# A change to a kernel

A Trainium2 kernel in raw Bass. Each change is traced through the code before it is run; then its result is given, and at the end why.

## The inputs

From the reference program:

~~~python
D_MODEL = 1024
BATCH = 1
SEQ = 256
DEPTH = 1
GRID_W = 64
CTX_LEN = 256
HEAD_DIM = 64
NA_HEADS = 8
NA_WIN_R = 8
NA_WIN_C = 16
GQA_HEADS = 8
GQA_KV_HEADS = 2
Q_BLOCK = 128
ROPE_THETA = 10000.0
N_EXPERTS = 32
TOP_K = 4
D_FF = D_MODEL
SWIGLU_LIMIT = 7.0
SWIGLU_ALPHA = 1.702
EXPERT_BLOCK = 128
NORM_EPS = 1e-6
NA_WIDTH = NA_HEADS * HEAD_DIM
GQA_WIDTH = GQA_HEADS * HEAD_DIM
GQA_KV_WIDTH = GQA_KV_HEADS * HEAD_DIM
IN_SPLITS = (NA_WIDTH, NA_WIDTH, GQA_KV_WIDTH, GQA_KV_WIDTH, NA_WIDTH, GQA_WIDTH, D_MODEL, D_MODEL)
KV_COLS = 2 * NA_WIDTH + 2 * GQA_KV_WIDTH
IN_COLS = sum(IN_SPLITS)
CHUNK = 64
GLA_HEADS = 4
GLA_DK = 64
GLA_DV = 128
GLA_LOWRANK = 16
GLA_TAU = 16.0
FOX_HEADS = 8
FOX_HD = 64
D_FF_2 = 2816
CONV_W = 3
EPS = 1e-6
GLA_WIDTH = GLA_HEADS * GLA_DV
FOX_WIDTH = FOX_HEADS * FOX_HD
IN_COLS_2 = sum(IN_SPLITS_2)
IN_OFFSETS = tuple(int(v) for v in np.cumsum(IN_SPLITS_2)[:-1])
_drawn_inputs = setup_inputs
def setup_inputs(seed=0):
    out = dict(first_inputs(seed))
    for name, value in second_inputs(seed + 1).items():
        if name != "x":
            out[name + "_2"] = value
    return out
def setup_inputs(seed=0):
    import zlib
    import numpy as np
    out = dict(_drawn_inputs(seed))
    spreads = {}
    factors = {'g_post_ffn': 2.977,
     'rpb': 3.609,
     'g_qnorm': 4.543,
     'g_knorm': 4.834,
     'b_router': 2.822,
     'b_gu': 6.633,
     'b_dn': 8.0,
     'norm_mix_g_2': 3.873,
     'gla_alpha_b_2': 3.783,
     'gla_out_norm_g_2': 8.0,
     'fox_q_norm_g_2': 8.0,
     'fox_k_norm_g_2': 8.0,
     'gate_b_2': 3.987,
     'norm_ffn_g_2': 12.512,
     'conv_b_2': 17.303,
     'norm_final_g_2': 7.811}
    for name, (base, spread) in spreads.items():
        noise = np.random.default_rng([zlib.crc32(name.encode()), seed]).standard_normal(out[name].shape)
        drawn = base * np.exp(spread * noise) if base else spread * noise
        out[name] = __import__('jax').numpy.asarray(drawn.astype(out[name].dtype))
    for name, factor in factors.items():
        out[name] = (out[name] * factor).astype(out[name].dtype)
    return out
~~~

## The kernel

This version passes the check below. Parts that the changes do not touch are left out, as marked.

~~~python
from contextlib import ExitStack
import concourse.bass as bass
import numpy as np
from concourse import mybir
F32 = mybir.dt.float32
I32 = mybir.dt.int32
ALU = mybir.AluOpType
ACT = mybir.ActivationFunctionType
AX = mybir.AxisListType
P = 128
D = 1024
KD = D // P
# ... lines 13 to 16 left out
DH = 64
# ... lines 18 to 27 left out
RING = 6
# ... lines 29 to 103 left out
HEAD1 = 2 + 2 + 2 + 2
FIRST_PAIRS = 2
# ... lines 106 to 112 stand in the diff
N_STREAM2 = 10 + 2 + 2 + 11 + 6
FIRST_MOD = [0, 1, 4, 5]
# ... lines 115 to 119 left out
FOX_STEPS = 8
PARTS = list(range(11)) + [12, 13, 11] + [14, 15, 16, 17, 19, 18] + [20, 23, 21, 22]
MEANS = [0, 1, 2, 3, 4, 6, 5, 7, 8, 9, 10, 11]
def two_blocks(nc, A, out):
    with ExitStack() as ctx:
# ... lines 125 to 142 left out
        PB = [ctx.enter_context(nc.psum_tensor(f"proj{i}", [P, 512], F32)) for i in range(4)]
# ... lines 144 to 146 left out
        def region(at, *dims, parts=P):
            n = int(np.prod(dims))
            assert at + n <= ARENA
            v = arena[0:parts, at:at + n]
            if len(dims) == 2:
                v = v.rearrange("p (a b) -> p a b", b=dims[1])
            elif len(dims) == 3:
                v = v.rearrange("p (a b c) -> p a b c", b=dims[1], c=dims[2])
            return v
# ... lines 156 to 196 left out
        mergedT = region(4096, KD, T)
        gain1 = region(10240, D)
# ... lines 199 to 206 left out
        scaled_mix = region(7168, TT, 512)
# ... lines 208 to 322 left out
        landed = [sem(f"slot_landed{i}") for i in range(RING)]
# ... lines 324 to 337 left out
        bank_done = sem("bank_done")
# ... lines 339 to 374 left out
        merged_ready = sem("merged_ready")
# ... lines 376 to 383 left out
        part_sq = sem("half_token_squares_ready")
# ... lines 385 to 398 left out
        y_weights = sem("pair_and_output_weight_sums_ready")
        y_tokens = sem("pair_and_output_token_sums_ready")
        y_added = sem("pair_and_output_product_added")
# ... lines 402 to 404 left out
        half_copied = sem("pair_product_copied")
# ... lines 406 to 479 left out
        N1 = len(stream1)
        used1 = [None] * 21
        for n, at in enumerate(FIRST_MOD):
            used1[at] = (mod_slots, n + 1)
        for at, used in zip(IN_SLOT, ((bank_done, 4), (bank_done, 6), (half_done, 7), (half_done, 14),
                                      (bank_done, HEAD1))):
            used1[at] = used
        for n, at in enumerate(GATE_SLOT):
            used1[at] = (gate_done, 4 * n + 4 if n < 2 else WHOLE_GATES + 7 * (n - 1))
        for n, at in enumerate(MOD_SLOT):
# ... lines 490 to 497 stand in the diff
        last1 = [max(n for n in range(N1) if n % RING == s) for s in range(RING)]
        stream2 = [A["stream2"][n] for n in range(N_STREAM2)]
# ... lines 500 to 512 left out
        def slot(n, *dims):
            v = ring[:, n % RING, 0:int(np.prod(dims))]
            return v.rearrange("p (k c) -> p k c", c=dims[1])
# ... lines 516 to 543 left out
        def pair_weight(g, k_half, h):
            return slot(PAIR_SLOTS[g][h], KD, 512)[:, 4 * k_half:4 * k_half + 4, :]
        def up_half(bank_):
            return bank_[:, 0:T].rearrange("p (c t) -> p c t", c=2)
        def up_block(n, k_half, j):
            W = slot(UP0 + n, KD, 512).rearrange("p k (c j f) -> p k c j f", c=2, j=2)
# ... lines 550 to 555 stand in the diff
        def early_weight(q, k_half, h):
            return slot(GATE_SLOT[2 + q], KD, 512)[:, 4 * k_half:4 * k_half + 4, 256 * h:256 * h + 256]
# ... lines 558 to 578 left out
        def half_of(h):
            return slice(512 * h, 512 * h + 512)
# ... lines 581 to 584 left out
        def _(sp):
            def load(n):
                if n >= RING:
                    sp.wait_ge(*used1[n - RING])
                size = int(np.prod(shape1[n])) // (2 if n == IN_SLOT[1] else 1)
                sp.dma_start(ring[:, n % RING, 0:size], stream1[n][:, 0:size]).then_inc(landed[n % RING], 16)
# ... lines 591 to 594 left out
            sp.dma_start(xtok[:], A["xtok"]).then_inc(x_in, 16)
            sp.dma_start(ctok, A["ctxtok"]).then_inc(ctx_in, 16)
# ... lines 597 to 600 left out
            def first_turn(s):
                if s:
                    sp.wait_ge(landed[s], landed_before[s])
                sp.dma_start(wheel(s), part_of(slice(0, 1), s)).then_inc(landed[s] if s else first_landed, 16)
            def second_turn(s):
                sp.wait_ge(landed[s], LANDED_FIRST)
                sp.dma_start(wheel(RING + s), part_of(slice(1, 2), s)).then_inc(landed[s], 16)
            first_turn(2)
            for s, part_ in ((1, 4), (2, 5)):
                sp.wait_ge(*used1[last1[s]])
                first_turn(part_)
            sp.wait_ge(pv_done, PAIRS)
# ... lines 613 to 623 stand in the diff
                sp.wait_ge(up_slot, RING + s - AHEAD + 1)
                second_turn(s)
            sp.wait_ge(route_dve, 5)
            n_items = sp.value_load(table[0:1, T_ITEMS:T_ITEMS + 1], min_val=NE, max_val=ITEMS - 1)
            n_turns = sp.value_load(table[0:1, T_TURNS:T_TURNS + 1], min_val=NE, max_val=NE + 1)
            def later_turn(g, place):
                e = sp.value_load(table[0:1, bass.ds(g + T_EXPERT, 1)], min_val=0, max_val=NE - 1)
                last = sp.snap(g * 16 + (LANDED_FIRST - 16))
                for s in range(RING):
# ... lines 633 to 636 left out
                    sp.wait_ge(up_slot, used)
                    sp.wait_ge(landed[s], last)
                    sp.dma_start(wheel(place_of(place, s)), part_of(bass.ds(e, 1), s)).then_inc(landed[s], 16)
# ... lines 640 to 647 left out
            for n in range(N2):
                if n < RING:
                    sp.wait_ge(up_slot, n_items * RING + (n + 1))
                else:
                    sp.wait_ge(*used2[n - RING])
                size = int(np.prod(shape2[n]))
                sp.dma_start(ring[:, n % RING, 0:size], stream2[n][:, 0:size]).then_inc(landed2[n % RING], 16)
            for tt in range(TT):
                for made, h in ((final_ready, LATE[tt]), (final_early, 1 - LATE[tt])):
                    sp.wait_ge(made, tt + 1)
# ... lines 658 to 669 left out
        def _(act):
            n_step = [0]
            def step(ins):
                n_step[0] += 1
                ins.then_inc(act_step, 1)
                act.wait_ge(act_step, n_step[0])
# ... lines 676 to 742 left out
            for tt in range(TT):
                act.wait_ge(heads_turned, tt + 1)
                nc.scalar.activation(qbT[:, tt], AS[tt][:, :].rearrange("p (a b) -> p a b", b=P), ACT.Copy,
                                     scale=DH ** -0.5).then_inc(heads_copied, 1)
# ... lines 747 to 777 left out
            for w in range(PAIRS):
# ... lines 779 to 787 left out
                if w < WHOLE_GATES:
                    act.wait_ge(gate_done, w + 1)
                    nc.scalar.activation(gates[:, w, :], PB[w % 2][:, 0:T], ACT.Tanh, scale=0.5).then_inc(gate_free, 1)
# ... lines 791 to 807 left out
            act.dma_start(gain1, mod_dram[0, :].partition_broadcast(P)).then_inc(gain1_in, 16)
# ... lines 809 to 811 left out
                act.dma_start(bgu[64 * n:64 * n + NE, :], A["b_gu"][:, n * D:n * D + D]).then_inc(bgu_in, 16)
# ... lines 813 to 825 stand in the diff
                act.wait_ge(mean_ready, MEANS.index(n) + 1)
                nc.scalar.activation(tok_r[:, n:n + 1], mean_ms[:, n:n + 1], ACT.Sqrt, bias=C("eps"))\
# ... lines 828 to 837 stand in the diff
            def copy_x_turned(c):
                act.wait_ge(x_turned, c + 1)
                nc.scalar.activation(hT[:, 4 * (c % 2):4 * (c % 2) + 4, tile_of(c // 2)],
# ... lines 841 to 848 stand in the diff
            copy_x_turned(0)
# ... lines 850 to 862 left out
            nc.scalar.activation(xg[:, 256:512], PB[0][:, 0:256], ACT.Copy).then_inc(xg_half, 1)
# ... lines 864 to 868 left out
            def expert_item(i, last=False):
# ... lines 870 to 873 left out
                nc.scalar.activation(esig, glu, ACT.Tanh, scale=0.5 * 1.702).then_inc(esig_ready, 1)
# ... lines 875 to 880 left out
                nc.scalar.activation(SelWT, PT[:, 0:T], ACT.Copy).then_inc(selwt_c, 1)
# ... lines 882 to 963 left out
            nc.scalar.activation(osq, og, ACT.Square).then_inc(gla_act, 1)
            pair_copy(1, 4, PB[0], fv[:, 1, :])
            act.wait_ge(gla_dve, 7)
            nc.scalar.activation(gla_ms, gla_ms, ACT.Sqrt, scale=1.0 / P, bias=C("eps")).then_inc(gla_act, 1)
# ... lines 968 to 970 left out
            def gate_tanh(g, h, dst, src):
                for c in range(2):
                    f = 4 * g + 2 * h + c
                    ins = nc.scalar.activation(dst[:, c, :], src[:, c, :], ACT.Tanh, scale=0.5,
                                               bias=half_gate_b[:, f:f + 1])
                return ins
            def gate_copies(g):
                first, _, third = gate_banks(g)
                for n, bank_, tt, h in ((1, first, 0, 0), (3, third, 1, 1), (4, first, 1, 0)):
# ... lines 980 to 988 stand in the diff
            def fox_tile_out(tt):
                act.wait_ge(pv_done, PAIRS + 4 * tt + 4)
                nc.scalar.activation(ofT[:, :, tt * P:tt * P + P], AO[:, :].rearrange("p (a b) -> p a b", b=P),
                                     ACT.Copy).then_inc(att_tile, 1)
            for w in range(FOX_STEPS):
                n = P * (w // 4 + 1)
                for j in range(2):
# ... lines 996 to 998 left out
                    nc.scalar.activation(Pm2[:, w % 2, j, 0:n], AS[j][:, 0:n], ACT.Exp,
# ... lines 1000 to 1006 stand in the diff
                if w == 7:
                    for tt in range(TT):
                        ev2(ogT[:, :, tt * P:tt * P + P], view=P)
# ... lines 1010 to 1016 left out
                nc.scalar.activation(PT2[:, w % 2, :, 0:n], PT[:, :].rearrange("p (a b) -> p a b", b=T)[:, :, 0:n],
                                     ACT.Copy).then_inc(fox_copied, 1)
# ... lines 1019 to 1028 left out
            def last_tap(s, j):
# ... lines 1030 to 1033 left out
                nc.scalar.activation(cv2[:, s % 2, j, :], up_raw[s % 2][:, 0, j, :], ACT.Identity,
                                     scale=col("conv_w", 2 * F2T + ft), bias=col("conv_b", ft)).then_inc(up_tap, 1)
            def gelu_parts(s):
                cv, ge = cv2[:, s % 2], ge2[:, s % 2]
                act.wait_ge(ffn_gate, 2 * s + 1)
                nc.scalar.activation(ge, cv, ACT.Square, scale=0.044715 ** 0.5).then_inc(ffn_act, 1)
# ... lines 1040 to 1061 left out
            def scale_early(tt):
# ... lines 1063 to 1065 left out
                nc.scalar.activation(final[:, tt, half_of(h)], final[:, tt, half_of(h)], ACT.Copy,
                                     scale=tok_r[:, 10 + tt:11 + tt]).then_inc(final_early, 1)
# ... lines 1068 to 1077 left out
        def _(dve):
            V = nc.vector
            n_step = [0]
            def step(ins):
                n_step[0] += 1
                ins.then_inc(dve_step, 1)
                dve.wait_ge(dve_step, n_step[0])
# ... lines 1085 to 1135 left out
            def mod_tile(m, j):
                n = MOD_SLOT[m]
                dve.wait_ge(landed[n % RING], 16 * (n // RING + 1))
                W = slot(n, 4, D)
# ... lines 1140 to 1310 left out
            def early_gate(w):
# ... lines 1312 to 1328 left out
                if w == 9:
                    V.tensor_tensor(tok_s3, h_block(0, 0), h_block(0, 1), ALU.subtract).then_inc(y_tokens, 1)
                    dve.wait_ge(y_tokens, 4 + 2)
                    V.tensor_tensor(tok_s4, h_block(1, 0), tok_s2, ALU.subtract).then_inc(y_tokens, 1)
# ... lines 1333 to 1354 left out
            def merge(B0, done, freed, freed0, ga, gb, dst, ready, between=None):
                for j in range(KD):
                    B = B0 + j
                    dve.wait_ge(done, B + 1)
# ... lines 1359 to 1361 left out
                    V.tensor_tensor(dst[:, j, :], ga(j), gb(j), ALU.add).then_inc(ready, 1)
                    if between is not None:
# ... lines 1364 to 1373 stand in the diff
            V.memset(POSI, 0.0)
            V.memset(WI, 0.0)
# ... lines 1376 to 1381 left out
            def token_mean(n):
                dve.wait_ge(part_sq, 1 + max(PARTS.index(2 * n), PARTS.index(2 * n + 1)))
# ... lines 1384 to 1421 left out
            def expert_one_hot(at):
                V.tensor_copy(OHb[0:NE, :], OH[:, at].to_broadcast([NE, CAP]))
# ... lines 1424 to 1440 stand in the diff
            top_logits(0)
            dve.wait_ge(x_turned, 4)
# ... lines 1443 to 1450 left out
            one_hot(0, slice(0, 1)).then_inc(sel_first, 1)
            dve.wait_ge(route_pe, 1)
            positions(1)
            one_hot(1, slice(0, 1)).then_inc(sel_ready, 1)
# ... lines 1455 to 1578 left out
            dve.wait_ge(part_sq, 11)
# ... lines 1580 to 1584 left out
            dve.wait_ge(part_sq, 14)
# ... lines 1586 to 1603 left out
            def pair_second_sum(g):
                dve.wait_ge(half_done, 14 + 7 * g + 1)
# ... lines 1606 to 1639 stand in the diff
            dve.wait_ge(gla_pe, 3)
            zf = Z[:, 512:528].rearrange("p (t h) -> p t h", h=NH)
# ... lines 1642 to 1675 left out
            for n in range(1, 3):
# ... lines 1677 to 1681 left out
                    step(ins)
# ... lines 1683 to 1689 stand in the diff
                f3 = fsq.rearrange("p t (h d) -> p (t h) d", d=DH)
# ... lines 1691 to 1735 left out
            def gate_sums_ahead(g):
# ... lines 1737 to 1739 left out
                V.tensor_tensor(gate_weight(g, 0, 1), gate_weight(g, 0, 1), gate_weight(g, 0, 0), ALU.subtract)\
# ... lines 1741 to 1747 stand in the diff
                dve.wait_ge(gate_done, GATES1 + 7 * g + 2)
# ... lines 1749 to 1755 stand in the diff
                first, _, third = gate_banks(g)
# ... lines 1757 to 1797 left out
            dve.wait_ge(gate_free, PAIRS + 2 * FOX_STEPS)
# ... lines 1799 to 1801 left out
            def output_weight_sums(j):
                k2 = slice(2 * (j % 2), 2 * (j % 2) + 2)
                if j < 2:
                    dve.wait_ge(landed2[12 % RING], land2(12))
                    dve.wait_ge(landed2[13 % RING], land2(13))
                    V.tensor_tensor(y_t[:, 0, k2], W22[:, k2], W12[:, k2], ALU.subtract).then_inc(y_weights, 1)
# ... lines 1808 to 1822 stand in the diff
                dve.wait_ge(bank_done2, Y0 + n)
                V.tensor_tensor(xtok[:, tt, half_of(h)], xtok[:, tt, half_of(h)], bank_[:, :], ALU.add)\
                 .then_inc(x_half if done else y_added, 1)
# ... lines 1826 to 1830 left out
            def normed_token(tt):
                token_mean(8 + tt)
                token_rstd(8 + tt)
                for h in range(2):
# ... lines 1835 to 1858 stand in the diff
                dve.wait_ge(actT_ready, j + 1)
# ... lines 1860 to 1862 left out
            def first_weight_sums(n):
                dve.wait_ge(landed2[(DN0 + n) % RING], land2(DN0 + n))
                W = down_pairs(n)
# ... lines 1866 to 1961 left out
            for n in range(6):
                W = down_pairs(n)
# ... lines 1964 to 1970 left out
            for n in range(6):
                W = down_pairs(n)
# ... lines 1973 to 1996 left out
        def _(pe):
# ... lines 1998 to 2025 left out
            def need(n):
                if state[0] is BANKS1:
                    pe.wait_ge(landed[n % RING], 16 * (n // RING + 1))
                else:
                    pe.wait_ge(landed2[n % RING], land2(n))
# ... lines 2031 to 2037 left out
            def tokens(W, src, tt, n=512, inside={}):
                pb = bank()
                for k in range(KD):
                    if k in inside:
                        inside[k]()
                    ins = mm(pb[:, 0:n], src[:, k, tt * P:tt * P + P], W[:, k, 0:n], start=k == 0, stop=k == KD - 1)
                ins.then_inc(state[1], 1)
            def mod_rows_of(half, slots_, pb):
                for m in slots_:
                    n = FIRST_MOD[2 * half + m]
                    need(n)
                    W = slot(n, 4, D)
# ... lines 2050 to 2293 left out
            halves = [(slice(CAP * b, CAP * b + CAP), slice(512 * b, 512 * b + 512)) for b in range(2)]
            def up_biases():
                for parts, feats in halves:
                    for n in range(2):
                        rows_ = slice(64 * n, 64 * n + 64)
# ... lines 2299 to 2313 stand in the diff
            turn_x(3)
            pe.wait_ge(ohb_ready, 1)
# ... lines 2316 to 2344 left out
            def down_biases():
                pe.wait_ge(route_dve, 5)
                for tt in range(TT):
                    for h in range(2):
                        mm(PB[2 * tt + h][:, :], wT[:, tile_of(tt)], bdn[:, half_of(h)], start=True, stop=False,
                           skip_group_check=True)
# ... lines 2351 to 2366 left out
            def combine(tt):
                for h in range(2):
                    rows_ = slice(CAP * h, CAP * h + CAP)
                    ins = mm(PB[2 * tt + h][:, :], SelWT[rows_, tile_of(tt)], yb[rows_, :], start=False, stop=False,
                             skip_group_check=True)
                return ins
            def expert_item(i, turn_, place, first=False):
                def weights(s, at):
# ... lines 2375 to 2490 left out
            tokens(slot(0, KD, 512), hT, 0, inside={4: lambda: pe.wait_ge(hT_ready, 2),
# ... lines 2492 to 2508 left out
            for b in range(2):
                features(slot(1, KD, 512), hT, 2 * b)
            def pair_product(g, n, bank_, tokens_, weights, start=True):
                for k in range(4):
                    ins = mm(bank_[:, :], tokens_[:, k, :], weights[:, k, :], start=start and k == 0, stop=k == 3,
                             skip_group_check=True)
                ins.then_inc(half_done, 1)
# ... lines 2516 to 2559 stand in the diff
            pair_3(0)
            pair_4(0)
# ... lines 2562 to 2586 left out
                if n:
                    ins.then_inc(gla_pe, 1)
# ... lines 2589 to 2595 stand in the diff
            for tt in range(TT):
                for s in range(tt + 1):
                    ins = mm(PB[3][:, T + tt * NH:T + (tt + 1) * NH], tri[:, s, tt * P:tt * P + P], logf[:, s, :],
                             start=s == 0, stop=s == tt, skip_group_check=True)
# ... lines 2600 to 2626 left out
            pair_6(1)
            pair_7(1)
# ... lines 2629 to 2637 stand in the diff
                    ins.then_inc(bank_done2, 1)
# ... lines 2639 to 2674 left out
            def gate_products_1(g):
                first, second, third = gate_banks(g)
                need(6 + g)
                if g < 2:
                    pe.wait_ge(act_evac2, 5 if g == 0 else 8)
                else:
# ... lines 2681 to 2711 stand in the diff
                        ins = nc.tensor.transpose(pb[:, c * P:c * P + P], og[:, tt, c * P:c * P + P], ident)
# ... lines 2713 to 2715 left out
            for w in range(FOX_STEPS):
                if w == FOX_STEPS - 1:
# ... lines 2718 to 2723 left out
                if w < FOX_STEPS - 1:
                    fox_scores(w + 1)
# ... lines 2726 to 2732 stand in the diff
                for k in range(4):
                    if last is not None and k == 3:
                        last()
                    ins = mm(bank_[:, :], tokens_[:, k, :], weights[:, k, :], start=start and k == 0, stop=k == 3,
                             skip_group_check=True)
                ins.then_inc(bank_done2, 1)
            need(12)
            need(13)
            pe.wait_ge(merged_ready2, 5)
# ... lines 2742 to 2759 stand in the diff
            def up_product(bank_, weights, tokens_, start=True):
                for c in range(2):
                    for k in range(4):
                        ins = mm(bank_[:, c * P:c * P + P], weights[:, k, c, :], tokens_[:, k, :], start=start and c + k == 0,
                                 stop=k == 3, skip_group_check=True)
# ... lines 2765 to 2806 left out
            def down_product(bank_, acts, weights, start=True, pair_ready=None):
                for j in range(F2T // 2):
                    if pair_ready is not None:
                        pair_ready(j)
                    ins = mm(bank_[:, :], acts[:, j, :], weights(j), start=start and j == 0, stop=j == F2T // 2 - 1,
                             skip_group_check=not start)
# ... lines 2813 to 2840 left out
def slots(w, cols):
# ... lines 2842 to 2844 left out
    for lo, hi in cols:
        flat = tiles[:, :, lo:hi].reshape(P, -1)
# ... lines 2847 to 2895 left out
    both = np.stack([get("c")[0], get("c_ctx")])
# ... lines 2897 to 2919 left out
~~~

## The check

Each version is built for the chip and then run in the instruction-level simulator with its race detector on. The run must end, and the outputs must be finite and agree with the reference within bounds. A version can fail by a data race, a semaphore race, a deadlock, NaN or inf, wrong values, a read of memory that it has not written, or a refusal by the build. The simulator fills memory that was never written with NaN and refuses most reads of bytes that still belong to an earlier tile.

## Change 1, to the kernel above

~~~diff
--- before.py
+++ after.py
@@ -106,7 +106,7 @@
 POST_AT = 11
 WHOLE_GATES = 8
 GATES1 = WHOLE_GATES + 7 * 2
-BANKS1 = ["none"] * 2 + ["act"] * (HEAD1 - 2) + ["dve"] * (8 + 4)
+BANKS1 = ["none"] * 2 + ["act"] * (HEAD1 - 2) + ["dve"] * 8
 BANKS2 = ["act"] * (4 + 4 + 2) + ["dve"] * 8
 PAIR_SLOTS = [(3, 4), (5, 2)]
 N_STREAM1 = 4 + 5 + 8 + 4 + 2 + 2
@@ -490,8 +490,8 @@
             used1[at] = (mod_used, n + 1)
         M1 = HEAD1
         used1 += [(bank_done, M1 + 8)] * 2
-        used1 += [(bank_done, M1 + 8 + 3), (bank_done, M1 + 8 + 4)]
-        assert len(used1) == N1 and M1 + 12 == len(BANKS1)
+        used1 += [(bank_done, M1 + 8 + 7), (bank_done, M1 + 8 + 5)]
+        assert len(used1) == N1 and M1 + 8 == len(BANKS1)
         landed_before = [16 * len([n for n in range(N1) if n % RING == s]) for s in range(RING)]
         LANDED_FIRST = landed_before[0]
         assert landed_before == [LANDED_FIRST] + [LANDED_FIRST - 16] * (RING - 1)
@@ -550,6 +550,15 @@
             return W[:, 4 * k_half:4 * k_half + 4, :, j, :]
         def h_block(k_half, tt):
             return hT[:, 4 * k_half:4 * k_half + 4, tt * P:tt * P + P]
+        mix_t = region(2048, 4, 512)
+        mix_s1, mix_s2, mix_s4 = (region(512 * i, 4, P) for i in range(3))
+        def mix_weight(k_half, h):
+            return slot(23 + h, KD, 512)[:, 4 * k_half:4 * k_half + 4, :]
+        def mix_block(k_half, tt):
+            return mergedT[:, 4 * k_half:4 * k_half + 4, tt * P:tt * P + P]
+        def four(flat):
+            return flat.rearrange("p (a t) -> p a t", t=P)
+        mix_out = [[region(1536, 4, P), mix_block(0, 0)], [region(2048, 4, P), mix_block(1, 0)]]
         tok_s1, tok_s2 = (region(18432 + 512 * i, 4, P) for i in range(2))
         tok_s3, tok_s4 = (region(10240 + 512 * i, 4, P) for i in range(2))
         early_t = region(8192, 4, T)
@@ -613,11 +622,13 @@
             first_turn(1)
             sp.wait_ge(bank_done, M1 + 8)
             first_turn(0)
-            for s, part_ in ((3, 0), (4, 1), (5, 2)):
+            for s, part_ in ((3, 0), (4, 1)):
                 sp.wait_ge(*used1[last1[s]])
                 second_turn(part_)
             sp.wait_ge(*used1[last1[0]])
             first_turn(3)
+            sp.wait_ge(*used1[last1[5]])
+            second_turn(2)
             sp.wait_ge(logits_done, TT)
             second_turn(AHEAD - 1)
             for s in range(AHEAD, RING):
@@ -813,13 +824,13 @@
             act.dma_start(bdn, A["b_dn"]).then_inc(bgu_in, 16)
             act.dma_start(arena[:, 12288:12800], A["small2"]).then_inc(small2_in, 16)
             n_part = [0]
-            def square_half(src):
+            def square_half(src, view=lambda flat: flat):
                 n = n_part[0]
                 n_part[0] += 1
                 if n >= 2:
                     act.wait_ge(part_sq, n - 1)
                 scratch = [spare, spare_in, spare_mid, spare_final][0 if n < 8 else 1 if n < 16 else n // 4 - 2][n % 2]
-                nc.scalar.activation(scratch, src, ACT.Square, scale=D ** -0.5,
+                nc.scalar.activation(view(scratch), src, ACT.Square, scale=D ** -0.5,
                                      accum_out=part_ms[:, PARTS[n]:PARTS[n] + 1])\
                   .then_inc(part_sq, 1)
             def token_root(n):
@@ -828,10 +839,13 @@
                   .then_inc(tok_root, 1)
             def load_table(func):
                 nc.scalar.activation(dummy, C("one"), func)
+            def mix_copy(n, bank_, tt, h):
+                act.wait_ge(bank_done, M1 + 8 + n)
+                nc.scalar.activation(mix_out[tt][h], four(bank_[:, :]), ACT.Copy).then_inc(half_copied, 1)
             def squares_of_y(tt):
-                for h in range(2):
-                    act.wait_ge(bank_done, M1 + 8 + 2 * tt + h + 1)
-                    square_half(PB[2 * tt + h][:, :])
+                for h, added in ((0, 1), (1, 2)) if tt == 0 else ((1, 3), (0, 4)):
+                    act.wait_ge(y_added, 18 + added)
+                    square_half(mix_out[tt][h], four)
             def square_of_x(c, nth=None):
                 act.wait_ge(x_half, (c if nth is None else nth) + 1)
                 square_half(xtok[:, c // 2 % TT, half_of(c % 2)])
@@ -841,8 +855,13 @@
                                      [PT, AO][c % 2][:, :].rearrange("p (a b) -> p a b", b=P), ACT.Copy)\
                   .then_inc(xT_ready, 1)
             load_table(ACT.Sqrt)
+            mix_copy(1, PB[0], 0, 0)
+            act.wait_ge(y_tokens, 8 + 3)
+            mix_copy(3, PB[1], 1, 1)
+            mix_copy(4, PB[0], 0, 1)
             squares_of_y(0)
             token_root(0)
+            mix_copy(6, PB[0], 1, 0)
             square_of_x(0)
             square_of_x(1)
             token_root(1)
@@ -980,9 +999,9 @@
                     act.wait_ge(gate_done, GATES1 + 7 * g + n)
                     nc.scalar.activation(gate_out(g, tt, h), up_half(bank_), ACT.Copy).then_inc(gate_free, 1)
             def gate_curves(g):
-                act.wait_ge(y_added, 30 + 3 * g + 1)
+                act.wait_ge(y_added, 34 + 3 * g + 1)
                 gate_tanh(g, 0, gate_out(g, 0, 0), gate_out(g, 0, 0))
-                act.wait_ge(y_added, 30 + 3 * g + 3)
+                act.wait_ge(y_added, 34 + 3 * g + 3)
                 gate_tanh(g, 1, gate_pair(g, 1), gate_pair(g, 1))
                 act.wait_ge(gate_done, GATES1 + 7 * g + 7)
                 gate_tanh(g, 0, gate_out(g, 1, 0), up_half(gate_banks(g)[0])).then_inc(gate_free, 1)
@@ -1000,7 +1019,7 @@
                                          bias=nmax[:, 2 * (w % 2) + j:2 * (w % 2) + j + 1],
                                          accum_out=den[:, w % 2, j:j + 1]).then_inc(exp_done, 1)
                 if w == 0:
-                    act.wait_ge(y_added, 18 + 10)
+                    act.wait_ge(y_added, 22 + 10)
                     nc.scalar.activation(esr, gr, ACT.Tanh, scale=0.5).then_inc(gla_act, 1)
                 if w == 5:
                     fox_tile_out(0)
@@ -1364,10 +1383,36 @@
                         between(j)
             dve.wait_ge(gate_free, PAIRS)
             sigmoid_gates(gates)
+            M11, M21, M12, M22 = mix_weight(0, 0), mix_weight(1, 0), mix_weight(0, 1), mix_weight(1, 1)
+            def mix_weight_sums(j):
+                k2 = slice(2 * (j % 2), 2 * (j % 2) + 2)
+                if j < 2:
+                    for n in (23, 24):
+                        dve.wait_ge(landed[n % RING], 16 * (n // RING + 1))
+                    V.tensor_tensor(mix_t[:, k2], M22[:, k2], M12[:, k2], ALU.subtract).then_inc(y_weights, 1)
+                elif j < 4:
+                    V.tensor_tensor(M12[:, k2], M12[:, k2], M11[:, k2], ALU.subtract).then_inc(y_weights, 1)
+            def mix_add(n, done, tt, h, bank_, other):
+                dve.wait_ge(bank_done, M1 + 8 + n)
+                dve.wait_ge(half_copied, 6 + done)
+                V.tensor_tensor(mix_out[tt][h], other, four(bank_[:, :]), ALU.add).then_inc(y_added, 1)
             merge(M1, bank_done, dve_evac, 0, lambda j: gates[:, j, :], lambda j: gates[:, KD + j, :],
-                  mergedT, merged_ready)
+                  mergedT, merged_ready, between=mix_weight_sums)
             dve.wait_ge(merged_ready, KD)
+            V.tensor_tensor(mix_s1, mix_block(0, 1), mix_block(1, 1), ALU.add).then_inc(y_tokens, 1)
+            dve.wait_ge(y_tokens, 8 + 1)
+            V.tensor_tensor(mix_s2, mix_s1, mix_block(0, 0), ALU.subtract).then_inc(y_tokens, 1)
             V.memset(bgu, 0.0).then_inc(bgu_zeroed, 1)
+            dve.wait_ge(bank_done, M1 + 8 + 1)
+            dve.wait_ge(y_weights, 16 + 2)
+            V.tensor_tensor(M11, mix_t, M11, ALU.add).then_inc(y_weights, 1)
+            V.tensor_tensor(mix_block(0, 1), mix_block(0, 0), mix_block(0, 1), ALU.subtract)
+            dve.wait_ge(y_tokens, 8 + 2)
+            V.tensor_tensor(mix_s4, mix_block(1, 0), mix_s2, ALU.subtract).then_inc(y_tokens, 1)
+            dve.wait_ge(bank_done, M1 + 8 + 2)
+            dve.wait_ge(y_weights, 16 + 5)
+            V.tensor_tensor(M21, M21, M11, ALU.subtract).then_inc(y_weights, 1)
+            mix_add(2, 1, 0, 0, PB[2], mix_out[0][0])
             OH_first = ident[0:NE, 0:NE]
             V.memset(OHb, 0.0)
             V.memset(logit, SENTINEL)
@@ -1424,17 +1469,30 @@
                 V.tensor_copy(OHb[64:64 + NE, :], OH[:, at].to_broadcast([NE, CAP])).then_inc(ohb_ready, 1)
             expert_one_hot(slice(0, 1))
             dve.wait_ge(gain1_in, 16)
+            def scale_mix(tt, h):
+                return V.tensor_tensor(four(scaled_mix[:, h, :]), mix_out[tt][h], four(gain1[:, half_of(h)]), ALU.mult)
             for tt in range(TT):
-                dve.wait_ge(part_sq, 4 * tt + 1)
-                V.tensor_tensor(scaled_mix[:, 0, :], PB[2 * tt][:, :], gain1[:, half_of(0)], ALU.mult)
+                if tt:
+                    dve.wait_ge(y_added, 18 + 3)
+                    mix_add(7, 4, 1, 0, PB[3], mix_out[1][0])
+                    dve.wait_ge(y_added, 18 + 4)
+                    scale_mix(1, 0)
+                    scale_mix(1, 1)
+                else:
+                    dve.wait_ge(y_added, 18 + 1)
+                    scale_mix(0, 0)
+                    mix_add(5, 3, 0, 1, PB[1], mix_out[0][1])
+                    dve.wait_ge(y_added, 18 + 2)
+                    scale_mix(0, 1)
                 token_mean(2 * tt)
-                step(V.tensor_tensor(scaled_mix[:, 1, :], PB[2 * tt + 1][:, :], gain1[:, half_of(1)], ALU.mult))
                 token_rstd(2 * tt)
                 for h in range(2):
                     V.scalar_tensor_tensor(out=xtok[:, tt, half_of(h)], in0=scaled_mix[:, h, :],
                                            scalar=tok_r[:, 2 * tt:2 * tt + 1], in1=xtok[:, tt, half_of(h)],
                                            op0=ALU.mult, op1=ALU.add).then_inc(x_half, 1)
                 if tt == 0:
+                    dve.wait_ge(half_copied, 6 + 4)
+                    V.tensor_tensor(mix_out[1][1], mix_out[1][1], mix_out[1][0], ALU.add).then_inc(y_added, 1)
                     dve.wait_ge(x_half, 2)
                     token_mean(1)
                     token_rstd(1)
@@ -1606,34 +1664,34 @@
                 V.tensor_tensor(pair_weight(g, 0, 0), y_t[:, g], pair_weight(g, 0, 0), ALU.add).then_inc(y_weights, 1)
             def pair_fourth_sum(g):
                 dve.wait_ge(half_done, 14 + 7 * g + 2)
-                dve.wait_ge(y_weights, 16 + 5 + 2 * g)
+                dve.wait_ge(y_weights, 22 + 5 + 2 * g)
                 V.tensor_tensor(pair_weight(g, 1, 0), pair_weight(g, 1, 0), pair_weight(g, 0, 0), ALU.subtract)\
                  .then_inc(y_weights, 1)
             def pair_first(g, W_):
-                dve.wait_ge(half_copied, 6 + 3 * g + 1)
+                dve.wait_ge(half_copied, 10 + 3 * g + 1)
                 dve.wait_ge(half_done, 14 + 7 * g + 2)
                 V.tensor_tensor(W_[:, 0, :], W_[:, 0, :], PB[1][:, :], ALU.add).then_inc(y_added, 1)
             def pair_third(g, W_, V_):
-                dve.wait_ge(half_copied, 6 + 3 * g + 3)
+                dve.wait_ge(half_copied, 10 + 3 * g + 3)
                 V.tensor_tensor(V_[:, 1, :], V_[:, 1, :], W_[:, 1, :], ALU.add).then_inc(y_added, 1)
             def pair_second(g, W_, V_):
                 dve.wait_ge(half_done, 14 + 7 * g + 5)
                 V.tensor_tensor(V_[:, 0, :], W_[:, 1, :], PB[2][:, :], ALU.add).then_inc(y_added, 1)
             def pair_fourth(g, W_, V_):
                 dve.wait_ge(half_done, 14 + 7 * g + 6)
-                dve.wait_ge(y_added, 18 + 6 * g + 2)
+                dve.wait_ge(y_added, 22 + 6 * g + 2)
                 V.tensor_tensor(V_[:, 1, :], V_[:, 1, :], PB[3][:, :], ALU.add).then_inc(y_added, 1)
                 V.tensor_tensor(W_[:, 1, :], W_[:, 1, :], PB[3][:, :], ALU.add).then_inc(y_added, 1)
             def pair_last(g, W_):
                 dve.wait_ge(half_done, 14 + 7 * g + 7)
-                dve.wait_ge(y_added, 18 + 6 * g + 5)
+                dve.wait_ge(y_added, 22 + 6 * g + 5)
                 V.tensor_tensor(W_[:, 1, :], W_[:, 1, :], PB[1][:, :], ALU.add).then_inc(y_added, 1)
             dve.wait_ge(hT_ready, 4)
             V.tensor_tensor(hs1, h_block(0, 1), h_block(1, 1), ALU.add).then_inc(y_tokens, 1)
             V.tensor_tensor(hs3, h_block(0, 0), h_block(0, 1), ALU.subtract)
-            dve.wait_ge(y_tokens, 8 + 1)
+            dve.wait_ge(y_tokens, 11 + 1)
             V.tensor_tensor(hs2, hs1, h_block(0, 0), ALU.subtract).then_inc(y_tokens, 1)
-            dve.wait_ge(y_tokens, 8 + 2)
+            dve.wait_ge(y_tokens, 11 + 2)
             V.tensor_tensor(hs4, h_block(1, 0), hs2, ALU.subtract).then_inc(y_tokens, 2)
             pair_sums_ahead(0)
             dve.wait_ge(gla_act, 3)
@@ -1683,7 +1741,7 @@
                 else:
                     ins.then_inc(gla_dve, 1)
             pair_last(0, fq)
-            dve.wait_ge(y_added, 18 + 6)
+            dve.wait_ge(y_added, 22 + 6)
             dve.wait_ge(gla_pe, 5)
             for src, at in ((fq, 0), (fk, 16)):
                 s3 = src.rearrange("p t (h d) -> p (t h) d", d=DH)
@@ -1741,7 +1799,7 @@
                  .then_inc(y_weights, 1)
             def gate_second_sum(g):
                 dve.wait_ge(gate_done, GATES1 + 7 * g + 1)
-                dve.wait_ge(y_weights, 24 + 4 * g + 1)
+                dve.wait_ge(y_weights, 30 + 4 * g + 1)
                 V.tensor_tensor(gate_weight(g, 0, 0), gate_t[g % 2], gate_weight(g, 0, 0), ALU.add).then_inc(y_weights, 1)
             def gate_first_quarter(g):
                 dve.wait_ge(gate_free, PAIRS + 4 * g + 1)
@@ -1749,7 +1807,7 @@
                 V.tensor_tensor(gate_out(g, 0, 0), gate_out(g, 0, 0), up_half(gate_banks(g)[1]), ALU.add)\
                  .then_inc(y_added, 1)
             def gate_fourth_sum(g):
-                dve.wait_ge(y_weights, 24 + 4 * g + 3)
+                dve.wait_ge(y_weights, 30 + 4 * g + 3)
                 V.tensor_tensor(gate_weight(g, 1, 0), gate_weight(g, 1, 0), gate_weight(g, 0, 0), ALU.subtract)\
                  .then_inc(y_weights, 1)
             def gate_middle_quarters(g):
@@ -1808,15 +1866,15 @@
                 elif j < 4:
                     V.tensor_tensor(W12[:, k2], W12[:, k2], W11[:, k2], ALU.subtract).then_inc(y_weights, 1)
                 elif j < 6:
-                    dve.wait_ge(y_weights, 40 + j - 1)
+                    dve.wait_ge(y_weights, 46 + j - 1)
                     V.tensor_tensor(y_t[:, 1, k2], y_t[:, 0, k2], W11[:, k2], ALU.add).then_inc(y_weights, 1)
             merge(M2, bank_done2, dve_evac2, 0, lambda j: gate2_tile[j], lambda j: gate2_tile[KD + j], merged2,
                   merged_ready2, between=output_weight_sums)
             dve.wait_ge(merged_ready2, KD)
             V.tensor_tensor(y_s1, y_tokens_of(0, 1), y_tokens_of(1, 1), ALU.add).then_inc(y_tokens, 1)
-            dve.wait_ge(y_tokens, 12 + 1)
+            dve.wait_ge(y_tokens, 15 + 1)
             V.tensor_tensor(y_s2, y_s1, y_tokens_of(0, 0), ALU.subtract).then_inc(y_tokens, 1)
-            dve.wait_ge(y_tokens, 12 + 2)
+            dve.wait_ge(y_tokens, 15 + 2)
             V.tensor_tensor(y_s4, y_tokens_of(1, 0), y_s2, ALU.subtract).then_inc(y_tokens, 1)
             V.tensor_tensor(y_tokens_of(0, 1), y_tokens_of(0, 0), y_tokens_of(0, 1), ALU.subtract).then_inc(y_tokens, 1)
             def add_output(n, bank_, tt, h, done=False):
@@ -1835,24 +1893,24 @@
                     norm_half(hn2, tt, h, 8 + tt, gain_ffn)
             add_output(1, y_banks[0], 0, 0)
             early_up_sums(0)
-            dve.wait_ge(y_added, 42 + 1)
+            dve.wait_ge(y_added, 46 + 1)
             add_output(2, y_banks[1], 0, 0, done=True)
-            dve.wait_ge(y_weights, 40 + 6)
+            dve.wait_ge(y_weights, 46 + 6)
             V.tensor_tensor(W21, W21, y_t[:, 1], ALU.subtract).then_inc(y_weights, 1)
             add_output(3, y_banks[2], 1, 1)
             add_output(4, y_banks[0], 0, 1)
-            dve.wait_ge(y_added, 42 + 2)
+            dve.wait_ge(y_added, 46 + 2)
             add_output(4, y_banks[0], 1, 1)
             add_output(4, y_banks[0], 1, 0)
-            dve.wait_ge(y_added, 42 + 3)
+            dve.wait_ge(y_added, 46 + 3)
             add_output(5, y_banks[2], 0, 1, done=True)
             dve.wait_ge(gain_ffn_in, 16)
             normed_token(0)
-            dve.wait_ge(y_added, 42 + 5)
+            dve.wait_ge(y_added, 46 + 5)
             add_output(6, y_banks[3], 1, 1, done=True)
             early_up_sums(1)
             add_output(6, y_banks[3], 1, 0)
-            dve.wait_ge(y_added, 42 + 6)
+            dve.wait_ge(y_added, 46 + 6)
             add_output(7, y_banks[2], 1, 0, done=True)
             normed_token(1)
             def pair_sums(j):
@@ -2299,15 +2357,34 @@
                         ins = mm(AS[n][parts, :], OHb[rows_, :], bgu[rows_, feats], start=True, stop=False,
                                  skip_group_check=True)
                 ins.then_inc(bias_added, 1)
+            def mix_product(bank_, tokens_, weights, start=True):
+                for k in range(4):
+                    ins = mm(bank_[:, :], tokens_[:, k, :], weights[:, k, :], start=start and k == 0, stop=k == 3,
+                             skip_group_check=True)
+                ins.then_inc(bank_done, 1)
+            need(23)
+            need(24)
+            pe.wait_ge(merged_ready, 5)
+            mix_product(PB[0], mix_block(0, 0), mix_weight(0, 0))
             pe.wait_ge(merged_ready, KD)
-            need(23)
-            tokens(slot(23, KD, 512), mergedT, 0)
-            need(24)
-            tokens(slot(24, KD, 512), mergedT, 0)
-            tokens(slot(23, KD, 512), mergedT, 1)
+            mix_product(PB[2], mix_block(1, 0), mix_weight(1, 0))
+            pe.wait_ge(y_tokens, 8 + 1)
+            pe.wait_ge(y_weights, 16 + 4)
+            mix_product(PB[1], mix_s1, mix_weight(0, 1))
+            pe.wait_ge(y_tokens, 8 + 2)
+            pe.wait_ge(y_weights, 16 + 5)
+            pe.wait_ge(half_copied, 6 + 1)
+            mix_product(PB[0], mix_s2, mix_weight(0, 0), start=False)
+            pe.wait_ge(y_tokens, 8 + 3)
+            pe.wait_ge(half_copied, 6 + 2)
+            mix_product(PB[1], mix_s4, mix_weight(1, 1), start=False)
+            pe.wait_ge(half_copied, 6 + 3)
+            mix_product(PB[0], mix_block(0, 1), mix_t, start=False)
+            pe.wait_ge(y_weights, 16 + 6)
+            mix_product(PB[3], mix_block(1, 1), mix_weight(1, 0))
             turn_x(0)
             turn_x(1)
-            tokens(slot(24, KD, 512), mergedT, 1)
+            pe.wait_ge(y_added, 18 + 4)
             router(0)
             idle_turns(AS[0], 5)
             turn_x(2)
@@ -2516,44 +2593,44 @@
             def pair_1(g):
                 need(PAIR_SLOTS[g][0])
                 if g:
-                    pe.wait_ge(half_copied, 6 + 3)
+                    pe.wait_ge(half_copied, 10 + 3)
                 else:
                     pe.wait_ge(act_evac2, 1)
                 pair_product(g, 1, PB[0], h_block(0, 0), pair_weight(g, 0, 0))
             def pair_2(g):
                 if g:
-                    pe.wait_ge(y_added, 18 + 6)
+                    pe.wait_ge(y_added, 22 + 6)
                 else:
                     pe.wait_ge(act_evac2, 2)
                 pair_product(g, 2, PB[1], h_block(1, 0), pair_weight(g, 1, 0))
             def pair_3(g):
                 if g:
-                    pe.wait_ge(y_added, 18 + 3)
+                    pe.wait_ge(y_added, 22 + 3)
                 else:
                     pe.wait_ge(act_evac2, 3)
-                pe.wait_ge(y_tokens, 8 + 1)
-                pe.wait_ge(y_weights, 16 + 2 + 2 * g)
+                pe.wait_ge(y_tokens, 11 + 1)
+                pe.wait_ge(y_weights, 22 + 2 + 2 * g)
                 pair_product(g, 3, PB[2], hs1, pair_weight(g, 0, 1))
             def pair_4(g):
-                pe.wait_ge(y_tokens, 8 + 2)
-                pe.wait_ge(half_copied, 6 + 3 * g + 1)
-                pe.wait_ge(y_weights, 16 + 5 + 2 * g)
+                pe.wait_ge(y_tokens, 11 + 2)
+                pe.wait_ge(half_copied, 10 + 3 * g + 1)
+                pe.wait_ge(y_weights, 22 + 5 + 2 * g)
                 pair_product(g, 4, PB[0], hs2, pair_weight(g, 0, 0), start=False)
             def pair_5(g):
                 need(PAIR_SLOTS[g][1])
-                pe.wait_ge(y_tokens, 8 + 4)
-                pe.wait_ge(half_copied, 6 + 3 * g + 2)
+                pe.wait_ge(y_tokens, 11 + 4)
+                pe.wait_ge(half_copied, 10 + 3 * g + 2)
                 pair_product(g, 5, PB[2], hs4, pair_weight(g, 1, 1), start=False)
             def pair_6(g):
                 if g:
-                    pe.wait_ge(y_added, 18 + 5)
+                    pe.wait_ge(y_added, 22 + 5)
                     pe.wait_ge(gla_act, 9)
                 else:
                     pe.wait_ge(act_evac2, 4)
                 pair_product(g, 6, PB[3], hs3, y_t[:, g])
             def pair_7(g):
-                pe.wait_ge(y_weights, 16 + 6 + 2 * g)
-                pe.wait_ge(y_added, 18 + 6 * g + 1)
+                pe.wait_ge(y_weights, 22 + 6 + 2 * g)
+                pe.wait_ge(y_added, 22 + 6 * g + 1)
                 pair_product(g, 7, PB[1], h_block(1, 1), pair_weight(g, 1, 0))
             pair_1(0)
             pair_2(0)
@@ -2589,7 +2666,7 @@
             pair_7(0)
             logf = Z[:, 512:528].rearrange("p (t h) -> p t h", h=NH)
             pe.wait_ge(gla_dve, 2)
-            pe.wait_ge(y_added, 18 + 5)
+            pe.wait_ge(y_added, 22 + 5)
             for s in range(TT):
                 for row0 in (0, 64):
                     mm(PB[3][row0:row0 + NH, 0:T], logf[:, s, :], tri[:, s, :], start=s == 0, stop=s == 1)
@@ -2629,9 +2706,9 @@
             pe.wait_ge(qb_ready, 2)
             for tt in range(TT):
                 for src in (fq, fk):
-                    pe.wait_ge(half_copied, 6 + 6)
+                    pe.wait_ge(half_copied, 10 + 6)
                     if B[0] > 4:
-                        pe.wait_ge(y_added, 18 + 12)
+                        pe.wait_ge(y_added, 22 + 12)
                     pb = bank()
                     for c in range(4):
                         ins = nc.tensor.transpose(pb[:, c * P:c * P + P], src[:, tt, c * P:c * P + P], ident)
@@ -2681,31 +2758,31 @@
                     pe.wait_ge(gate_free, PAIRS + 4 * (g - 1))
                 gate_product(first, h_block(0, 0), gate_weight(g, 0, 0))
                 if g:
-                    pe.wait_ge(y_added, 30 + 3 * g - 2)
+                    pe.wait_ge(y_added, 34 + 3 * g - 2)
                 else:
                     pe.wait_ge(act_evac2, 6)
                 gate_product(second, h_block(1, 0), gate_weight(g, 1, 0))
                 if g:
-                    pe.wait_ge(y_added, 30 + 3 * g)
+                    pe.wait_ge(y_added, 34 + 3 * g)
                 else:
                     pe.wait_ge(act_evac2, 7)
-                pe.wait_ge(y_weights, 24 + 4 * g + 2)
+                pe.wait_ge(y_weights, 30 + 4 * g + 2)
                 gate_product(third, hs1, gate_weight(g, 0, 1))
                 pe.wait_ge(gate_free, PAIRS + 4 * g + 1)
-                pe.wait_ge(y_weights, 24 + 4 * g + 3)
+                pe.wait_ge(y_weights, 30 + 4 * g + 3)
                 gate_product(first, hs2, gate_weight(g, 0, 0), start=False)
             def gate_products_2(g):
                 first, _, third = gate_banks(g)
                 pe.wait_ge(gate_free, PAIRS + 4 * g + 3)
                 gate_product(first, hs3, gate_t[g % 2], start=False)
                 gate_product(third, hs4, gate_weight(g, 1, 1), start=False)
-                pe.wait_ge(y_weights, 24 + 4 * g + 4)
-                pe.wait_ge(y_added, 30 + 3 * g + 2)
+                pe.wait_ge(y_weights, 30 + 4 * g + 4)
+                pe.wait_ge(y_added, 34 + 3 * g + 2)
                 gate_product(first, h_block(1, 1), gate_weight(g, 1, 0), start=False)
             def turn_gated():
                 pe.wait_ge(gla_dve, 9)
                 pe.wait_ge(gate_free, PAIRS + 4 * (FOX_STEPS // 2 - 1))
-                pe.wait_ge(y_added, 30 + 3 * (FOX_STEPS // 2) - 2)
+                pe.wait_ge(y_added, 34 + 3 * (FOX_STEPS // 2) - 2)
                 for tt in range(TT):
                     pb = bank()
                     for c in range(4):
@@ -2726,7 +2803,7 @@
                 if w:
                     fox_values(w - 1)
             fox_values(FOX_STEPS - 1)
-            pe.wait_ge(y_added, 30 + 3 * (FOX_STEPS // 2))
+            pe.wait_ge(y_added, 34 + 3 * (FOX_STEPS // 2))
             pe.wait_ge(gate_free, PAIRS + 2 * FOX_STEPS)
             branches(10, 11, ogT, ofT, att_tile, 4 + 2)
             def output_product(bank_, tokens_, weights, start=True, last=None):
@@ -2742,18 +2819,18 @@
             output_product(y_banks[0], y_tokens_of(0, 0), y_weight(0, 0))
             pe.wait_ge(merged_ready2, KD)
             output_product(y_banks[1], y_tokens_of(1, 0), y_weight(1, 0))
-            pe.wait_ge(y_weights, 40 + 6)
-            pe.wait_ge(y_tokens, 12 + 1)
+            pe.wait_ge(y_weights, 46 + 6)
+            pe.wait_ge(y_tokens, 15 + 1)
             output_product(y_banks[2], y_s1, y_weight(0, 1))
-            pe.wait_ge(y_tokens, 12 + 2)
-            pe.wait_ge(y_added, 42 + 1)
+            pe.wait_ge(y_tokens, 15 + 2)
+            pe.wait_ge(y_added, 46 + 1)
             output_product(y_banks[0], y_s2, y_t[:, 1], start=False)
-            pe.wait_ge(y_tokens, 12 + 3)
-            pe.wait_ge(y_added, 42 + 2)
+            pe.wait_ge(y_tokens, 15 + 3)
+            pe.wait_ge(y_added, 46 + 2)
             output_product(y_banks[2], y_s4, y_weight(1, 1), start=False)
-            pe.wait_ge(y_tokens, 12 + 4)
+            pe.wait_ge(y_tokens, 15 + 4)
             output_product(y_banks[3], y_tokens_of(0, 1), y_t[:, 0])
-            pe.wait_ge(y_weights, 40 + 7)
+            pe.wait_ge(y_weights, 46 + 7)
             pe.wait_ge(x_half, 10)
             output_product(y_banks[2], y_tokens_of(1, 1), y_weight(1, 0),
                            last=lambda: [turn_normed(hn2, c, 4) for c in (0, 1)])
~~~

### Trace

1. Hunks, in order.
- Constants: `BANKS1` loses four "dve" entries. `used1` for slots 23 and 24 becomes `M1+8+7` and `M1+8+5`.
- Views: `mix_t` is arena 2048..4096 and `mix_s1/s2/s4` are 0..1536. `mix_out` is 1536..2048, `mix_block(0,0)`, 2048..2560 and `mix_block(1,0)`.
- SP: `second_turn(2)` moves behind `first_turn(3)`.
- ACT: squares take a view; four `mix_copy` calls are added; squares wait on `y_added`.
- DVE: weight sums run inside the merge, then token sums and `mix_add`; the scaling loop is rewritten.
- PE: four `tokens` calls become seven `mix_product` calls.
- Everywhere later: `half_copied` 6→10, `y_tokens` 8→11 and 12→15, `y_weights` 16→22, 24→30 and 40→46, `y_added` 18→22, 30→34 and 42→46.

2. Bank bookkeeping. M1 = HEAD1 = 8. `BANKS1` holds 2+6+8 = 16 entries, so `M1 + 8 == len(BANKS1)` holds. `used1` still gains four entries. `bank_done` stands at 16 after the branch products and reaches 23 after seven mix products.

3. Algebra. Let A11, A12, A21, A22 be `mix_block(0,0)`, `(1,0)`, `(0,1)`, `(1,1)`. The sums are s1 = A21+A22, s2 = s1−A11, S3 = A11−A21 (written over A21) and s4 = A12−s2. The weights are t = M22−M12, M12 becomes M12−M11 (T1), M11 becomes t+M11 (T2), and M21 becomes M21−T2 (−T4).
- Product 1: PB0 = A11·M11 (P1). Product 2: PB2 = A12·M21.
- Product 3: PB1 = s1·T1. Product 4: PB0 += s2·T2. Product 5: PB1 += s4·M22.
- Product 6: PB0 += S3·t. Product 7: PB3 = A22·(−T4).
- Copies take P1, then PB1 after 3, PB0 after 4, and PB0 after 6.
- Outputs: C11 = P1+PB2. C12 = (PB0 after 4)+(PB1 after 5). C22 = (PB1 after 3)+(PB0 after 6). C21 = (PB0 after 6)+PB3.
This is the Winograd form with every sign right.

4. Are old weights read before they change? M11 is rewritten after `bank_done, M1 + 8 + 1`, so product 1 has read it. M21 is rewritten after `M1 + 8 + 2`. M12 is rewritten at j=2,3, in pieces 0:2 and 2:4, after j=0,1 read the same pieces on the same engine. Product 3 waits `y_weights, 16 + 4`, product 4 waits 16+5, product 7 waits 16+6. The DVE wait on `merged_ready, KD` comes after the M12 subtractions, whose M11 reads precede it in a queue the Trainium skill's TensorE page calls strict FIFO.

5. Does product 1 hit a bank still being read? Merge products have B = 8..15, and by a B%4 rotation PB0's last is B=12, j=4. `pe.wait_ge(merged_ready, 5)` covers j=0..4, hence also blocks 0..3 that form `mix_block(0,0)`. The rotation itself is in omitted lines. The other three banks start after `merged_ready, KD`.

6. Accumulation groups. Products 4, 5 and 6 use `start=False` on banks whose bits products 1 and 3 set; each bank holds one group, so no other start clears them. As the Trainium skill says in "PSUM — Partial Sum Buffer", ACT and DVE cannot change the bits, and the hardware allows a synchronised read in mid-group. Reads are synchronised: product 4 waits `half_copied` 7, product 5 waits 8, product 6 waits 9. DVE reads PB1 after `bank_done` 21 and `half_copied` 9, when neither PE nor ACT touches that bank.

7. Aliased outputs. `mix_copy(3)` overwrites A12; its readers are product 2 (before `bank_done` 19) and s4 (`y_tokens, 8 + 3`). `mix_copy(4)` overwrites A11, read by product 1, s2 and S3, all ahead of s4. S3 has no increment, but s4 follows it after a wait, and product 6 comes after product 5's wait on 8+3. `mix_copy(6)` overwrites 2048..2560, part of `mix_t`; product 6 is done, and the M11 sum precedes `y_weights` 21, which product 4 awaited. No early overwrite here.

8. DVE tail. C11 raises `y_added` to 19, C12 to 20. C22 reads `mix_out[1][0]` after `half_copied` 10 and gives 21. C21 overwrites that buffer only after `dve.wait_ge(y_added, 18 + 3)`, giving 22. Squares for tile 0 wait 19 and 20, for tile 1 wait 21 (h=1) and 22 (h=0). The swapped halves land in parts 4 and 5, which are summed.

9. A `step(...)` around the second scaling vanished. Can `scalar_tensor_tensor` read stale `scaled_mix`? The Trainium skill's VectorE page warns that the drain does not protect a same-engine read. Between them stand `token_mean` and `token_rstd`: ACT's root waits `mean_ready`, raised by a DVE instruction queued behind the scalings, and its result goes to `tok_r`. The reciprocal's waits are in omitted lines; it needs ACT's root, so the chain passes through completion of a later DVE instruction. The suspicion closes as far as the print reaches.

10. Counts. `half_copied`: 6+4 = 10. `y_tokens`: three increments give 11, and the pair stage's 1+1+2 gives 15. `y_weights`: 4+1+1 = 6 gives 22; 24 and 40 shift by six. `y_added`: four give 22; 30 and 42 shift by four. Every printed later wait moves by the matching amount. `half_copied`, `y_weights` and `y_tokens` waits on all engines agree.

11. Deadlock. PE at product 3 needs DVE s1, which needs only the merge. DVE waits `bank_done` 17 after s2 and the `bgu` memset, so ACT's bias loads are not held. Product 4 needs ACT copy 1; copy 3 needs product 3 and s4; product 5 needs copy 3; product 6 needs copy 4; DVE C11 needs product 2 and copy 1. `turn_x(0)` and `turn_x(1)` come after product 7 and need the `x_half` of tile 0, which needs no tile-1 result. PE then waits `y_added` 22. DVE reaches it through `token_mean(1)`, which needs `square_of_x(0)` and `(1)`, queued on ACT behind copy 6 and before `copy_x_turned(0)`. No cycle.

12. Slots. 23%6 = 5 and 24%6 = 0. M22's last use is product 5 (`M1+13`), M21's is product 7 (`M1+15`). `first_turn(3)` waits for `last1[0]`, `second_turn(2)` now waits for `last1[5]`, the same pairing as before. DVE waits for both landings at j=0; their earlier users, 17 and 18, have release entries not printed.

13. Arena placement. `mix_t` is written at merge j=0, when PE may still read branch operands and DVE still needs `gates`. Where `gates`, the branch operands, `spare`, `OHb` and the extra `wheel` places lie is left out. These printed regions overlap neither 0..4096 nor one another: `mergedT` 4096..6144, `scaled_mix` 7168..8192, `gain1` 10240..11264, `small2` 12288..12800. The 0..2048 part is written only after all branch products, since product 1 follows them on PE. This stays unproven, not refuted.

14. Shapes. `four` turns 512 into 4×128 for bank, gain, scratch and `scaled_mix`, matching `mix_block`. Each DVE add has at most one PSUM input. Legal.

15. Weighing. No printed line yields a fault. The riskiest access is ACT overwriting A12 and A11, closed by `act.wait_ge(y_tokens, 8 + 3)` with the `bank_done` waits. The remaining risk is a hidden overlap in arena 0..4096, which would show as a race or wrong values. The forecast is that the version passes.

Verdict before the run: it passes the check (chance of passing: 77 in 100).

### Result

The version passed the check. It also gave the right result on a Trainium2 chip.

## Why change 1 passed

A near version failed with a data race:

~~~text
PsumBankConflict: PSUM bank conflict (core 0): DVE READ(proj0) and the earlier Activation READ(proj0) both use PSUM bank 0, partitions 0-31, and nothing orders them: the earlier instruction is Activation instruction #152 and engine DVE is only synchronized with Activation instructions through #151.
Prior Instruction I-1573 : ACT Activation wait:S[bank_done]>=22 out=[dt.float32@arena_ring_set+2048:[[50176, 128], [1, 512]]] in=[dt.float32@proj0_set:[[512, 128], [1, 512]], 0, 1, 0] func=ActivationFunctionType.Copy  update:S[pair_product_copied]++1
[cut]
~~~

From that version to this one:

~~~diff
--- before.py
+++ after.py
@@ -1474,4 +1474,5 @@
             for tt in range(TT):
                 if tt:
+                    dve.wait_ge(y_added, 18 + 3)
                     mix_add(7, 4, 1, 0, PB[3], mix_out[1][0])
                     dve.wait_ge(y_added, 18 + 4)
@@ -1491,5 +1492,6 @@
                                            op0=ALU.mult, op1=ALU.add).then_inc(x_half, 1)
                 if tt == 0:
-                    mix_add(6, 3, 1, 1, PB[0], mix_out[1][1])
+                    dve.wait_ge(half_copied, 6 + 4)
+                    V.tensor_tensor(mix_out[1][1], mix_out[1][1], mix_out[1][0], ALU.add).then_inc(y_added, 1)
                     dve.wait_ge(x_half, 2)
                     token_mean(1)
~~~

Bank 0 is the easiest place to break this version. `mix_copy(6, PB[0], 1, 0)` reads it on ACT once `bank_done` reaches 22, and the lower right output quarter needs the same sums.

The near version took them with `mix_add(6, 3, 1, 1, PB[0], mix_out[1][1])`. That add waits for `bank_done` 22 and `half_copied` 9, and 9 is only the copy after product 4. The copy after product 6 makes it 10. Both engines could therefore read PB0 after product 6. The message names this pair: `DVE READ(proj0)` against ACT I-1573, `wait:S[bank_done]>=22`, with DVE synchronized only through #151 while the copy is #152.

This version waits `dve.wait_ge(half_copied, 6 + 4)` and adds the SBUF copy `mix_out[1][0]`, so in the mix stage only ACT reads PB0. DVE reads PB1 only after `half_copied` 9, past ACT's copy of that bank (8). PB2 and PB3 have DVE as their sole reader there.

The deciding rule comes from the message and from the Trainium skill's page "PSUM — Partial Sum Buffer": two engines may not access one bank and quadrant at once, reads against reads included. By that page the near version's overlap could raise an error and return wrong data on the chip; not run.

The trace in hindsight. The forecast was right. Steps 6 and 8 carry it: the bank waits, and "C22 reads `mix_out[1][0]` after `half_copied` 10". Neither says that this keeps DVE off PB0 while ACT copies it, and step 15 names another access as riskiest.

Step 13 gives a false reason: 0..2048 is safe "since product 1 follows them on PE". `mix_s1` is written without waiting for product 1; `dve.wait_ge(merged_ready, KD)` orders it after the branch products.

Steps 5, 9, 12 and 13 rested in part on left-out lines: bank rotation, the waits in `token_rstd`, slot release entries, arena layout. The passes settle that no checked fault lay there on these inputs.

To carry over. When a product's partial sum stays in a PSUM bank and one engine copies it out, check that any second engine wanting the sum after it waits for a count that covers that copy, here 10 and not 9, even if both only read.
